# A change to a kernel

A Trainium2 kernel in Tile. Each change is traced through the code before it is run; then its result is given, and at the end why.

## The inputs

From the reference program:

~~~python
D_MODEL = 1024
BATCH = 1
SEQ = 256
DEPTH = 2
HEAD_DIM = 64
DSA_HEADS = 4
DSA_TOPK = 256
IDX_HEADS = 8
IDX_DIM = 32
FOX_HEADS = 6
NSA_HEADS = 6
NSA_KV_GROUPS = 2
NSA_HPG = NSA_HEADS // NSA_KV_GROUPS
NSA_CMP_LEN = 32
NSA_CMP_STRIDE = 16
NSA_SEL_BLOCK = 64
NSA_SEL_N = 16
NSA_WINDOW = 512
NSA_Q_BLOCK = 64
Q_BLOCK = 128
ROPE_THETA = 10000.0
LN_EPS = 1e-5
ALPHA = (2.0 * DEPTH) ** 0.25
BETA = (8.0 * DEPTH) ** -0.25
DSA_W = DSA_HEADS * HEAD_DIM
FOX_W = FOX_HEADS * HEAD_DIM
NSA_W = NSA_HEADS * HEAD_DIM
NSA_KV_W = NSA_KV_GROUPS * HEAD_DIM
MIX_W = DSA_W + FOX_W + NSA_W
IN_WIDTH = sum(w for _, w in IN_SPLITS)
MIX_WIDTH = D_MODEL
CONV_WIDTH = MIX_WIDTH // 2
CONV_GROUPS = 4
CONV_WIN = 31
DN_WIDTH = MIX_WIDTH - CONV_WIDTH
DN_HEADS = 4
DN_HEAD_DIM = DN_WIDTH // DN_HEADS
SHORT_CONV = 4
CHUNK = 64
D_FF_DENSE = 2816
N_EXPERTS = 8
TOP_K = 2
D_FF_EXPERT = 3584
N_DENSE = (DEPTH + 1) // 2
N_MOE = DEPTH // 2
DEEPNORM_ALPHA = (2 * DEPTH) ** 0.25
def setup_inputs(seed=0):
    out = dict(first_inputs(seed))
    for name, value in second_inputs(seed + 1).items():
        if name != "x":
            out[name + "_2"] = value
    return out
def setup_inputs(seed=0):
    import zlib
    import numpy as np
    out = dict(_drawn_inputs(seed))
    spreads = {}
    factors = {'b_ada': 8.0,
     'cmp_pe': 8.0,
     'ln_g': 2.718,
     'ln_b': 2.946,
     'conv_dw_b_2': 5.875,
     'conv_ln_g_2': 5.596,
     'conv_ln_b_2': 7.428,
     'out_norm_g_2': 8.0}
    for name, (base, spread) in spreads.items():
        noise = np.random.default_rng([zlib.crc32(name.encode()), seed]).standard_normal(out[name].shape)
        drawn = base * np.exp(spread * noise) if base else spread * noise
        out[name] = __import__('jax').numpy.asarray(drawn.astype(out[name].dtype))
    for name, factor in factors.items():
        out[name] = (out[name] * factor).astype(out[name].dtype)
    return out
~~~

## The kernel

This version passes the check below. Parts that the changes do not touch are left out, as marked.

~~~python
import math
from contextlib import ExitStack, contextmanager
from itertools import chain, product
import numpy as np
import concourse.bass as bass
import concourse.tile as tile
from concourse import mybir
from concourse._compat import with_exitstack
F32 = mybir.dt.float32
F32R = mybir.dt.float32r
BF = mybir.dt.bfloat16
I32 = mybir.dt.int32
AF = mybir.ActivationFunctionType
ALU = mybir.AluOpType
AX = mybir.AxisListType
PSUM = bass.MemoryType.PSUM
T = 256
D = 1024
KC = 8
UNIT = 2048
ALPHA = 4.0 ** 0.25
LN_EPS = 1e-5
NEG = -1e30
NE = 8
FF = 2816
FFE = 3584
NH = 22
SPLITS = (("dsa_q", 256), ("dsa_k", 64), ("dsa_v", 64), ("idx_q", 256), ("idx_k", 32), ("idx_w", 8),
# ... lines 29 to 31 left out
def _cols():
    at, off = {}, 0
    for name, w in SPLITS:
        at[name] = np.arange(off, off + w)
        off += w
    return at
def _nsa_pairs():
    return np.concatenate([np.concatenate([np.arange(j * 64, j * 64 + 64), np.arange((3 + j) * 64, (3 + j) * 64 + 64)])
                           for j in range(3)])
def _mix_order():
    return np.concatenate([np.arange(256), 640 + _nsa_pairs(), np.arange(256, 640)])
TM = {"R0": ("iq",), "R1": ("dk", "ik", "iw", "ff", "ng", "dv", "pad"), "R2": ("dq",), "R3": ("nq0", "nq1"),
      "R4": ("nq2", "ks"), "R5": ("kw", "vs"), "V0": ("fv0", "fv1"), "V1": ("fv2", "vw")}
WIN_UNITS = (("R1",), ("R0",), ("R2",), ("kc", "vc"), ("g0", "g1"), ("R5",), ("R4",), ("R3",), ("g2", "g3"), ("V1",),
             ("g4", "g5"), ("fk0", "fq0"), ("V0",), ("fk1", "fq1"), ("g6", "g7"), ("fk2", "fq2"))
def _win_cols(n):
    c = _cols()
    if n in TM:
        return np.concatenate([_win_cols(m) for m in TM[n]])
    if n[0] == "g":
        return c["gate"][_mix_order()[int(n[1]) * 128:int(n[1]) * 128 + 128]]
    name = {"iq": "idx_q", "dk": "dsa_k", "ik": "idx_k", "iw": "idx_w", "ff": "fox_f", "ng": "nsa_g", "dv": "dsa_v",
            "dq": "dsa_q", "fv": "fox_v", "fk": "fox_k", "fq": "fox_q", "nq": "nsa_q", "pa": "dsa_v"}.get(n[:2], "nsa_" + n)
    a = c[name]
    if n[:2] == "nq":
        a = a[_nsa_pairs()]
    return a[int(n[2]) * 128:int(n[2]) * 128 + 128] if n[-1].isdigit() else a
DN_FM = ("cv0", "cg0", "cv1", "cg1", "cv2", "cg2", "cv3", "cg3", "k0", "k1", "k2", "k3", "q0", "q1", "q2", "q3",
         "v0", "v1", "v2", "v3")
def _dn_cols(n):
    base = {"cv": 0, "cg": 512, "q": 1024, "k": 1536, "v": 2048, "z": 2560}[n[:-1]]
    return np.arange(base + int(n[-1]) * 128, base + int(n[-1]) * 128 + 128)
LEAD = ("ident", "stri", "iota", "before")
def _consts():
# ... lines 66 to 79 left out
    same = (p[:, None] // 64) == (p[None, :] // 64)
# ... lines 81 to 99 left out
    f["iota"] = np.tile(np.arange(128)[None, :], (128, 1))
# ... lines 101 to 103 left out
    f["before"] = np.tile(lo.reshape(1, 64), (128, 1))
    off, at, parts = 0, {}, []
    for k, v in sorted(f.items(), key=lambda i: i[0] not in LEAD):
        at[k] = (off, v.shape[1])
# ... lines 108 to 110 left out
CONST, CAT = _consts()
NLEAD = sum(CAT[k][1] for k in LEAD)
PC = {}
# ... lines 114 to 120 left out
NPC = _off
def _pack(i):
# ... lines 123 to 126 left out
    rep = lambda v: np.tile(v.reshape(1, -1), (128, 1))
# ... lines 128 to 142 left out
    def fm(w):
        k, n = w.shape
        b = w.reshape(k // 128, 128, n // 128, 128).transpose(1, 2, 0, 3)
        return np.ascontiguousarray(b)
    def tm(w):
        return w.reshape(8, 128, 256).transpose(1, 0, 2).reshape(128, UNIT)
    def km(w):
        return np.ascontiguousarray(w.reshape(-1, 2, 128, 1024).transpose(0, 2, 1, 3)).reshape(-1, 128, UNIT)
    for l in range(2):
        w = a["w_ada"][l]
        ws = w[:, :2048].reshape(8, 128, 4, 2, 256).transpose(3, 0, 2, 1, 4).reshape(8, 8, 128, 256)
        wg = w[:, 2048:].reshape(8, 128, 4, 256).transpose(0, 2, 1, 3).reshape(4, 8, 128, 256)
        w = np.concatenate([ws, wg]).transpose(0, 2, 1, 3)
        out[f"ada{l}"] = np.ascontiguousarray(w).reshape(12, 128, UNIT)
        w = a["w_in"][l]
        us = []
        for u in WIN_UNITS:
            if u[0] in TM:
                us.append(tm(w[:, _win_cols(u[0])]))
            else:
                us.append(fm(w[:, np.concatenate([_win_cols(n) for n in u])]).reshape(128, UNIT))
        out[f"win{l}"] = np.stack(us)
        out[f"wout{l}"] = km(a["w_out"][l][_mix_order()])
        c1 = a["cmp_w1"][l].reshape(2, 2, 16, 64, 64)
        c1 = c1.transpose(1, 3, 0, 2, 4).reshape(128, UNIT)
        out[f"cw1{l}"] = np.ascontiguousarray(c1)
        c2 = a["cmp_w2"][l].transpose(1, 0, 2)
        out[f"cw2{l}"] = np.ascontiguousarray(np.concatenate([c2, c2], 2)).reshape(64, 256)
        w = a["w_in_2"][l]
        us = [tm(w[:, 2560 + 256 * u:2816 + 256 * u]) for u in range(2)]
        us += [fm(w[:, np.concatenate([_dn_cols(DN_FM[2 * u]), _dn_cols(DN_FM[2 * u + 1])])]).reshape(128, UNIT)
               for u in range(10)]
        out[f"din{l}"] = np.stack(us)
# ... lines 176 to 178 left out
    g, u = fm(wg).reshape(128, NH, 1024), fm(wu).reshape(128, NH, 1024)
    out["ffu"] = np.ascontiguousarray(np.stack([g, u], 2).transpose(1, 0, 2, 3)).reshape(NH, 128, UNIT)
    for i in range(2):
        cs = slice(i * 128, i * 128 + 128)
        out["ffu"][i] = tm(np.concatenate([wg[:, cs], wu[:, cs]], 1))
    out["ffd"] = km(a["ffn_w_down_2"][0])
    for n in ("gate", "up"):
        w = a[f"moe_w_{n}_2"][0].reshape(8, 2, 4, 128, 7, 512)
        out["m" + n] = np.ascontiguousarray(w.transpose(0, 4, 1, 3, 2, 5)).reshape(8, 7, 2, 128, UNIT)
    w = a["moe_w_down_2"][0].reshape(8, 7, 2, 2, 128, 1024)
    out["mdown"] = np.ascontiguousarray(w.transpose(0, 1, 2, 4, 3, 5)).reshape(8, 7, 2, 128, UNIT)
    return out
class Net:
    def __init__(self, ctx, tc, d):
        self.tc, self.nc, self.d = tc, tc.nc, d
        nc = self.nc
        pool = lambda n, b, **k: ctx.enter_context(tc.tile_pool(name=n, bufs=b, **k))
# ... lines 196 to 199 left out
        self.px = pool("px", 1)
        self.sm = pool("small", 4)
        self.ps = pool("ps", 1, space=PSUM)
        self.lead = self.cp.tile([128, NLEAD], F32, name="lead")
        self.c = {k: self.lead[:, o:o + w] for k, (o, w) in CAT.items() if k in LEAD}
        self.ident = self.c["ident"]
        self.router = self.cp.tile([128, KC * NE], F32, name="router")
        self.ones = self.cp.tile([128, 128], F32, name="ones")
        self.half = self.cp.tile([128, 1], F32, name="half")
        nc.gpsimd.memset(self.ones, 1.0)
        nc.vector.memset(self.half, -0.5)
    def constants(self, pool):
        nc = self.nc
        self.pre = pool
        self.const = pool.tile([128, CONST.shape[1] - NLEAD], F32, name="const")
        self.pcol = pool.tile([128, NPC], F32, name="pcol")
        self.c.update({k: self.const[:, o - NLEAD:o - NLEAD + w] for k, (o, w) in CAT.items() if k not in LEAD})
        self.pc = {k: self.pcol[:, o:o + w] for k, (o, w) in PC.items()}
        self.identb = pool.tile([128, 128], BF, name="identb")
        self.mask = pool.tile([128, 128], BF, name="mask")
        self.maskc = pool.tile([128, 128], BF, name="maskc")
        self.mean512 = pool.tile([128, 128], F32, name="mean512")
        self.onecol = pool.tile([128, 8, 8], F32, name="onecol")
        self.eps = {}
        for n, v in (("ln", LN_EPS), ("l2", 1e-6)):
            self.eps[n] = pool.tile([128, 1], F32, name="eps_" + n)
# ... lines 226 to 230 left out
    def load_consts(self):
        nc, d = self.nc, self.d
        nc.sync.dma_start(self.const, d["const"][:, NLEAD:])
        nc.sync.dma_start(self.pcol, d["pcol"])
        nc.sync.dma_start(self.router, d["router"])
        nc.vector.tensor_copy(self.identb, self.ident)
        nc.vector.tensor_copy(self.mask, self.c["causal"])
        nc.vector.tensor_copy(self.maskc, self.c["cneg"])
    @contextmanager
    def ahead(self, n):
        tc = self.tc
        p = tc.cur_priority
        tc.cur_priority = max(0, p - n)
        yield
        tc.cur_priority = p + 1
    @contextmanager
    def lane(self, name, base):
        tc = self.tc
        p = tc.cur_priority
        tc.cur_priority = max(self.lanes.get(name, 0), base)
        yield
        self.lanes[name] = tc.cur_priority
        tc.cur_priority = p
    def onehot(self, r):
        return self.ident[:, r:r + 1].to_broadcast([128, 128])
    def psum(self, tag="mm"):
        return self.ps.tile([128, 512], F32, name=tag, tag=tag, bufs={"mm": 4, "s": 2}.get(tag, 1))
    def raw_unit(self, src):
        spare = bool(self.spare)
        r = self.spare.pop(0) if spare else None
        if r is None:
            r = self.raw.tile([128, UNIT], F32, name="raw")
        i = self.nc.sync.dma_start(r, src)
        self.after(i, self.load if spare else None)
        self.load = i
        return r
    def after(self, ins, prev):
        if prev is not None:
            info = mybir.DependencyInfo(mybir.DependencyClass.NoSync, mybir.DependencyReason.DATA)
            self.tc.add_manual_dep(ins.ins, prev.ins.name, info, reason="order")
    def weights(self, src, ahead=3000, hold=None, scale=None, pieces=(0,)):
        nc = self.nc
        with self.ahead(ahead):
# ... lines 274 to 277 left out
            h = self.whi.tile([128, UNIT], F32R, name="whi")
            lo = self.wlo.tile([128, UNIT], F32R, name="wlo")
            for i in pieces:
                v = slice(i * UNIT // len(pieces), (i + 1) * UNIT // len(pieces))
                a = nc.scalar.copy(h[:, v], r[:, v])
                b = nc.vector.tensor_tensor(lo[:, v], r[:, v], h[:, v].bitcast(F32), op=ALU.subtract)
# ... lines 284 to 286 left out
    def fm_chunk(self, out, h, lo, xh, xl, off, kcs, start=True, stop=True):
        nc = self.nc
        n = len(kcs)
        for i, k in enumerate(kcs):
            w = h[:, off + i * 128:off + i * 128 + 128]
            nc.tensor.matmul(out, w, xh[:, k], start=start and i == 0, stop=False)
            nc.tensor.matmul(out, w, xl[:, k], start=False, stop=False)
        for i, k in enumerate(kcs):
            nc.tensor.matmul(out, lo[:, off + i * 128:off + i * 128 + 128], xh[:, k], start=False,
                             stop=stop and i == n - 1)
    def fm_pair(self, src, xh, xl, tag="mm"):
        h, lo = self.weights(src)
        ps = self.psum(tag).rearrange("p (c t) -> p c t", c=2)
        for c in range(2):
            self.fm_chunk(ps[:, c], h, lo, xh, xl, c * 1024, range(KC))
        return ps
    def tm_first(self, srcs, xh, xl):
        w = [self.weights(s, hold=(None, None)) for s in srcs]
        ps = [self.psum().rearrange("p (b n) -> p b n", b=2) for _ in srcs]
        for tb in range(2):
            for (h, lo), p in zip(w, ps):
                self.tm_block(p[:, tb], h, lo, xh, xl, tb, True)
        return ps
    def tm_block(self, out, h, lo, xh, xl, tb, follow=False):
        nc = self.nc
        ts = slice(tb * 128, tb * 128 + 128)
        n = 0
        for a, b in ((xh, h), (xh, lo), (xl, h)) if follow else ((xh, h), (xl, h), (xh, lo)):
            for k in range(KC):
                nc.tensor.matmul(out, a[:, k, ts], b[:, k * 256:k * 256 + 256], start=n == 0, stop=n == 3 * KC - 1)
                n += 1
    def tm_unit(self, src, xh, xl, tag="mm"):
        h, lo = self.weights(src)
        ps = self.psum(tag).rearrange("p (b n) -> p b n", b=2)
        for tb in range(2):
            self.tm_block(ps[:, tb], h, lo, xh, xl, tb)
        return ps
    def onto(self, ps, w, yh, yl, j, tb, c, last):
        nc = self.nc
        ts = slice(tb * 128, tb * 128 + 128)
        h, lo = w
        mm = lambda a, b, end=False: nc.tensor.matmul(ps, a, b, start=False, stop=end, skip_group_check=True)
        for i in range(2):
            k, cs = 2 * j + i, slice(i * 1024 + c * 512, i * 1024 + c * 512 + 512)
            mm(yh[:, k, ts], h[:, cs])
            mm(yh[:, k, ts], lo[:, cs])
            mm(yl[:, k, ts], h[:, cs], last and i == 1)
# ... lines 334 to 341 left out
        def add(js):
            for j in js:
                w = self.weights(srcs[j], scale=scale)
                for tb in range(2):
                    for c in range(2):
                        self.onto(ps[tb][c], w, yh, yl, j, tb, c, False)
        def end(js, then):
            w = [self.weights(srcs[j], scale=scale) for j in js]
            for tb in range(2):
                for c in range(2):
                    for j, wj in zip(js, w):
                        self.onto(ps[tb][c], wj, yh, yl, j, tb, c, j == js[-1])
                then(tb, ps[tb])
        return add, end
    def parts(self):
        return (self.xp.tile([128, KC, T], F32R, name="xhi", tag="xhi"),
                self.xp.tile([128, KC, T], F32R, name="xlo", tag="xlo"))
    def split(self, xh, xl, v):
        a = self.nc.scalar.copy(xh, v)
        self.nc.vector.tensor_tensor(xl, v, xh.bitcast(F32), op=ALU.subtract)
        return a
    def rstd(self, out, var):
        return self.nc.gpsimd.tensor_tensor(out, var, self.half[:, 0:1].to_broadcast([128, var.shape[1]]), op=ALU.pow)
    def stats(self, parts, eps):
        nc = self.nc
        st = self.sm.tile([128, 2, 6], F32, name="bst")
        for c in range(2):
            nc.vector.bn_stats(st[:, c], parts[c])
        mv = self.sm.tile([128, 2], F32, name="mv")
        nc.vector.bn_aggr(mv, st)
        nc.vector.tensor_scalar(mv[:, 1:2], mv[:, 1:2], eps, None, op0=ALU.add)
        self.pow = self.rstd(mv[:, 1:2], mv[:, 1:2])
        return mv
    def norm(self, g, b, mod=None, into=None, whole=False):
        nc = self.nc
        x = self.px.tile([128, KC, T], F32, name="x", tag="x")
        xh, xl = (None, None) if whole else into or self.parts()
        def block(tb, ps):
            ts = slice(tb * 128, tb * 128 + 128)
            with self.ahead(6000):
                mv = self.stats(ps, LN_EPS / ALPHA ** 2)
                tr = []
                for c in range(2):
                    n = self.xp.tile([128, 512], F32, name="n", tag="sq", bufs=2)
# ... lines 386 to 390 left out
                def out(to, c, g, b, on_act):
                    for k in range(4):
                        q = 4 * c + k
                        o = to[:, q, ts] if to.shape[1] == KC else to[:, k]
                        gq, bq = g[:, q:q + 1], b[:, q:q + 1]
                        if on_act:
                            r = nc.scalar.activation(o, tr[c][:, k], AF.Identity, scale=gq, bias=bq)
                        else:
                            r = nc.vector.tensor_scalar(o, tr[c][:, k], gq, bq, op0=ALU.mult, op1=ALU.add)
                    return r
# ... lines 401 to 406 left out
                for c in range(2):
                    cs = slice(4 * c, 4 * c + 4)
                    if mod:
                        u = self.xp.tile([128, 4, 128], F32, name="u", tag="sq", bufs=2)
# ... lines 411 to 420 left out
    def ada(self, l):
        nc = self.nc
        cols = self.pre.tile([128, 16], F32, name=f"ada{l}")
        self.adac[l] = cols
        for first, n0, n in ((True, 0, 2), (False, 8, 1)):
# ... lines 426 to 437 left out
            if not first:
                self.grow[l] = row = self.pre.tile([128, 256], F32, name=f"grow{l}")
                b = self.xp.tile([128, 256], F32, name="bgate", tag="sq", bufs=2)
# ... lines 441 to 444 left out
            row = self.xp.tile([128, 512], F32, name="adarow", tag="sq", bufs=2)
# ... lines 446 to 453 left out
        if l:
            m = self.pre.tile([128, 16], F32, name="mod")
# ... lines 456 to 461 left out
    def rope(self, out, ps, hd, rep=1):
# ... lines 463 to 467 left out
        t = self.hw.tile([128, 2, 256], F32, name="t", tag="tmp", bufs=3)[:, :, :n]
        a = out if rep == 1 else self.hw.tile([128, 2, 256], F32, name="t", tag="tmp", bufs=3)[:, :, :n]
# ... lines 470 to 480 left out
    def turn(self, x, chunks=2):
        o = self.psum("s").rearrange("p (c t) -> p c t", c=2)
        for c in range(chunks):
            for tb in range(2):
                self.nc.tensor.transpose(o[:, c, tb * 128:tb * 128 + 128], x[:, tb, c * 128:c * 128 + 128], self.ident)
        return o
    def attend(self, o, q, kp, vs, bias=None, first=True, last=True, cum=None, gate=None):
        nc = self.nc
        pt = self.hw.tile([128, 2, 384], F32, name="pt", tag="pt")
        for tb in range(2):
            K = 128 * (tb + 1)
# ... lines 492 to 501 left out
            st = self.sm.tile([128, 6], F32, name="st")
            nc.vector.tensor_reduce(st[:, 0:2], s, axis=AX.X, op=ALU.max, negate=True)
            p = self.hw.tile([128, 2, K], F32, name="p", tag=f"p{tb}", bufs=2)
# ... lines 505 to 522 left out
    def hybrid(self, l, x, xh, xl):
        with ExitStack() as es:
            self.hw = es.enter_context(self.tc.tile_pool(name=f"hw{l}", bufs=1))
            return self._hybrid(l, x, xh, xl)
    def zero_tiles(self):
        hw = self.hw
        zero = lambda t: self.after(self.nc.gpsimd.memset(t, 0.0), self.hold[2])
        self.kp = {}
        self.ikp = hw.tile([128, 4, T], F32, name="ikp", tag="ikp")
        self.cumt = hw.tile([128, T], F32, name="cumt")
        zero(self.ikp)
        zero(self.cumt)
        for n in ("dk", "ks", "kw", "fk0", "fk2"):
            self.kp[n] = t = hw.tile([128, 2, T], F32, name="kp_" + n)
# ... lines 537 to 539 left out
    def _hybrid(self, l, x, uh, ul):
        nc, d, hw = self.nc, self.d, self.hw
        self.zero_tiles()
        sg = self.xp.tile([128, KC, T], F32, name="sg", tag="z")
        vs, vw = (hw.tile([128, 2, 128], F32, name=n) for n in ("vs", "vw"))
        vf = hw.tile([128, 2, 384], F32, name="vf")
        r1 = hw.tile([128, 2, 96], F32, name="r1")
        q = {}
        def qtile(n):
            q[n] = hw.tile([128, T], F32, name="q_" + n, tag="q", bufs=7)
            return q[n]
        cw2 = hw.tile([64, 2, 128], F32, name="cw2")
        nc.gpsimd.dma_start(cw2, d[f"cw2{l}"].rearrange("p (s o) -> p s o", s=2))
        mh = hw.tile([128, KC, T], F32R, name="mh")
        ml = hw.tile([128, KC, T], F32R, name="ml")
        def mixed(o, c):
            m = hw.tile([128, T], F32, name="m", tag="m")
            nc.vector.scalar_tensor_tensor(m, o, 0.5, sg[:, c], op0=ALU.mult, op1=ALU.mult)
            nc.scalar.copy(mh[:, c], m)
            nc.vector.tensor_tensor(ml[:, c], m, mh[:, c].bitcast(F32), op=ALU.subtract)
        vcol = lambda v, o: (lambda kb: v[:, kb, o:o + 64])
        def key(n, src):
            nc.scalar.activation(self.kp[n][0:64, 0], src[0:64], AF.Copy, scale=0.125)
            nc.scalar.activation(self.kp[n][64:128, 1], src[64:128], AF.Copy, scale=0.125)
        def dsa(c):
            o = self.psum("o")[:, :T]
            self.attend(o, q[f"dq{c}"], self.kp["dk"], [vcol(r1, 32)] * 2, self.dsab)
            mixed(o, c)
        def fox(c):
            o = self.psum("o")[:, :T]
            self.attend(o, q[f"fq{c}"], self.kp[f"fk{c}"], [vcol(vf, 128 * c + 64 * a) for a in range(2)], cum=2 * c)
            mixed(o, 5 + c)
        def nsa(j):
            o = self.psum("o")[:, :T]
            nc.tensor.matmul(o, self.vcb[0:30], self.pct[0:30, j], start=True, stop=False, skip_group_check=True)
            gate = lambda b: self.gates[:, :, 6 * b + j:6 * b + j + 4:3]
            self.attend(o, q[f"rq{j}"], self.kp["ks"], [vcol(vs, 64 * a) for a in range(2)], first=False, last=False,
                        gate=gate(1))
            self.attend(o, q[f"rq{j}"], self.kp["kw"], [vcol(vw, 64 * a) for a in range(2)], first=False, gate=gate(2))
            mixed(o, 2 + j)
        def rotated(n=256):
            return hw.tile([128, 2, 256], F32, name="rot", tag="rot", bufs=2)[:, :, :n]
        def raw_queries(ps, names):
            t = rotated(128 * len(names))
            nc.scalar.copy(t, ps[:, :, :128 * len(names)])
            o = self.turn(t, len(names))
            for c, n in enumerate(names):
                nc.scalar.copy(qtile(n), o[:, c])
        first = self.tm_first([d[f"win{l}"][u] for u in range(2)], uh, ul)
        for ui, names in enumerate(WIN_UNITS):
# ... lines 590 to 600 left out
            if n[0] == "g":
                c = int(n[1])
                th = hw.tile([128, 2, 256], F32, name="th", tag="tmp", bufs=3)
# ... lines 604 to 659 left out
            elif n == "V1":
# ... lines 661 to 664 left out
                G = hw.tile([128, D], F32, name="G", tag="ikp")
# ... lines 666 to 684 left out
    def small_tm(self, l, v):
        nc, hw = self.nc, self.hw
        self.iw = hw.tile([128, 2, 8], F32, name="iw")
        nc.vector.tensor_scalar(self.iw, v[:, :, 0:8], 8.0 ** -0.5, None, op0=ALU.mult)
        self.gates = hw.tile([128, 2, 18], F32, name="gates")
        nc.scalar.activation(self.gates, v[:, :, 14:32], AF.Tanh, scale=0.5)
        nc.vector.tensor_scalar(self.gates, self.gates, 0.5, 0.5, op0=ALU.mult, op1=ALU.add)
        f = hw.tile([128, 2, 6], F32, name="f")
        nc.vector.tensor_tensor(f, v[:, :, 8:14], self.pc["b_f", l][:, None].to_broadcast([128, 2, 6]), op=ALU.add)
        e = hw.tile([128, 2, 6], F32, name="fe")
# ... lines 695 to 704 left out
    def index(self, iq0, iq1):
        nc, hw = self.nc, self.hw
        self.dsab = []
        acc = []
        for tb in range(2):
            K = 128 * (tb + 1)
            a = hw.tile([128, K], F32, name=f"isc{tb}")
            for c, iq in enumerate((iq0, iq1)):
                for g in range(tb + 1):
# ... lines 714 to 716 left out
                    r = hw.tile([128, 512], F32, name="relu", tag="tmp", bufs=3)
# ... lines 718 to 728 left out
        with self.lane("topk", self.tc.cur_priority + 600):
            for r in range(8):
                for tb in range(2):
                    m8 = self.sm.tile([128, 8], F32, name="m8")
                    nc.vector.max(m8, acc[tb])
                    nc.vector.match_replace(acc[tb], m8, acc[tb], -3e38)
            for tb in range(2):
                K = 128 * (tb + 1)
                b = hw.tile([128, K], BF, name=f"dsab{tb}")
# ... lines 738 to 742 left out
    def compress(self, l, kc, vc, cw1, cw2):
        nc, hw = self.nc, self.hw
        cmp = hw.tile([128, 2, 2, T], F32, name="cmp", tag="ikp")
        for s, src in enumerate((kc, vc)):
# ... lines 747 to 759 left out
            h = hw.tile([64, 30], F32, name=f"ch{s}")
# ... lines 761 to 763 left out
            if s == 0:
                nc.tensor.matmul(ps2[:, 0:30], cw2[:, 0], h, start=True, stop=True)
                self.kcb = hw.tile([128, 30], F32, name="kcb")
                nc.vector.scalar_tensor_tensor(self.kcb, ps2[:, 0:30], 0.0625, self.c["bdk"], op0=ALU.mult, op1=ALU.mult)
            else:
                nc.tensor.matmul(ps2[0:30, 0:128], h, cw2[:, 1], start=True, stop=True)
                self.vcb = hw.tile([32, 128], F32, name="vcb")
                nc.vector.scalar_tensor_tensor(self.vcb[0:30], ps2[0:30, 0:128], 0.5, self.c["bdv"][0:30], op0=ALU.mult,
                                               op1=ALU.mult)
    def cmp_scores(self, nq):
        nc, hw = self.nc, self.hw
# ... lines 775 to 778 left out
        e = hw.tile([128, 2, 6, 15], F32, name="ce")
        m = hw.tile([128, 2, 6], F32, name="cm")
# ... lines 781 to 796 left out
        self.pct = hw.tile([32, 3, T], F32, name="pct")
# ... lines 798 to 804 left out
    def mixer(self, l, x, xh, xl, whole=False):
        with ExitStack() as es:
            self.hw = es.enter_context(self.tc.tile_pool(name=f"dw{l}", bufs=1))
            return self._mixer(l, x, xh, xl, whole)
    def _mixer(self, l, x, xh, xl, whole):
        nc, d, hw, pc, tc = self.nc, self.d, self.hw, self.pc, self.tc
        base = tc.cur_priority
        src = d[f"din{l}"]
        cpad = hw.tile([128, 4, 30 + T], F32, name="cpad")
        nc.gpsimd.memset(cpad[:, :, 0:30], 0.0)
        dba = hw.tile([128, KC * 8], F32, name="dba")
        nc.gpsimd.dma_start(dba, d[f"dba{l}"])
        bah, bal = (hw.tile([128, KC * 8], F32R, name=n) for n in ("bah", "bal"))
        self.split(bah, bal, dba)
        zg = hw.tile([128, 2, 512], F32, name="zg")
# ... lines 820 to 824 left out
        for c in range(4):
            ps = self.fm_pair(src[2 + c], xh, xl)
            th = hw.tile([128, T], F32, name="th", tag="c1", bufs=4)
# ... lines 828 to 831 left out
        cacc = hw.tile([128, 4, T], F32, name="cacc")
# ... lines 833 to 840 left out
        qk = hw.tile([128, 4, 2, T], F32, name="qk")
        vf = hw.tile([128, 4, T], F32, name="vf", tag="vf")
        ssp = self.psum("t")
        def short(n, ps):
            h = int(n[1])
            pad = hw.tile([128, 4 + T], F32, name="pad", tag="pad", bufs=3)
# ... lines 847 to 849 left out
            acc = hw.tile([128, T], F32, name="sacc", tag="c1", bufs=4)
# ... lines 851 to 858 left out
            sq = hw.tile([128, T], F32, name="sq1", tag="c1", bufs=4)
            nc.scalar.activation(sq, t, AF.Square)
            i = (0 if n[0] == "k" else 4) + h
            nc.tensor.matmul(ssp[0:8, 0:T], self.onecol[:, i], sq, start=i == 0, stop=i == 7, skip_group_check=True)
        for u in range(6, 12):
            ps = self.fm_pair(src[u], xh, xl)
            for c in range(2):
                short(DN_FM[2 * u - 4 + c], ps[:, c])
            if u == 8:
# ... lines 868 to 872 left out
                ba8 = hw.tile([8, T], F32, name="ba8")
                nc.scalar.copy(ba8, pb[0:8, 0:T])
                pb = self.psum("o")
                ba = hw.tile([128, 2, 8], F32, name="ba")
# ... lines 877 to 880 left out
        def joined():
            add, end = self.project(d[f"dout{l}"], yh, yl, x)
            with self.lane("fill", base + 20000):
                self.conv_norm(l, cacc, yh, yl)
                add((0, 1))
            return end
# ... lines 887 to 890 left out
    def conv_norm(self, l, a, yh, yl):
        nc, hw, pc = self.nc, self.hw, self.pc
# ... lines 893 to 897 left out
        for c in range(0, 4, 2):
            sq = self.xp.tile([128, 2, T], F32, name="sq", tag="sq", bufs=2)
            nc.scalar.activation(sq, a[:, c:c + 2], AF.Square)
            for j in range(2):
                nc.tensor.matmul(var[:, :T], self.mean512, sq[:, j], start=c + j == 0, stop=c + j == 3)
        rs = hw.tile([128, T], F32, name="crs", tag="c1", bufs=4)
        nc.scalar.activation(rs, var[:, :T], AF.Ln, bias=self.eps["ln"])
# ... lines 905 to 910 left out
    def softplus_neg(self, out, tmp, x, sign):
        nc = self.nc
        nc.scalar.activation(tmp, x, AF.Abs)
        nc.scalar.activation(tmp, tmp, AF.Exp, scale=-1.0)
        nc.scalar.activation(tmp, tmp, AF.Ln, bias=1.0)
        nc.vector.tensor_scalar(out, x, sign, 0.0, op0=ALU.mult, op1=ALU.min)
        nc.vector.tensor_tensor(out, out, tmp, op=ALU.subtract)
    def delta(self, l, ba, ssp, qk, vf, zg, yh, yl, joined):
        nc, hw, pc = self.nc, self.hw, self.pc
        self.tc.keep_in_program_order(nc.scalar.preload_act_table_set("natural_log_exp_and_others"))
        t4 = lambda n: hw.tile([128, 2, 4], F32, name=n)
        lb, tmp, g, sp = t4("lb"), t4("tmp4"), t4("g4"), t4("sp4")
        self.softplus_neg(lb, tmp, ba[:, :, 0:4], 1.0)
        at = t4("at")
        nc.vector.tensor_tensor(at, ba[:, :, 4:8], pc["dt", l][:, None].to_broadcast([128, 2, 4]), op=ALU.add)
        self.softplus_neg(sp, tmp, at, -1.0)
        al = hw.tile([128, 4], F32, name="al")
        nc.scalar.activation(al, pc["a_log", l], AF.Exp)
        nc.vector.tensor_tensor(g, sp, al[:, None].to_broadcast([128, 2, 4]), op=ALU.mult)
        ss8 = hw.tile([8, T], F32, name="ss8")
# ... lines 931 to 938 left out
        G = t4("G")
        nc.vector.tensor_copy(G, p[:, 0:8].rearrange("p (b h) -> p b h", b=2))
        glc = hw.tile([128, 4, 4], F32, name="glc")
        nc.vector.tensor_copy(glc, p[:, 8:24].rearrange("p (n h) -> p n h", n=4))
        egl = hw.tile([128, 4, 4], F32, name="egl")
        nc.scalar.activation(egl, glc, AF.Exp)
        gl = t4("gl")
        for c in range(2):
            r = slice(64 * c, 64 * c + 64)
            nc.vector.tensor_copy(gl[r], glc[r, c:4:2])
        lr = hw.tile([128, 2, 8], F32, name="lr")
        nc.vector.tensor_scalar(lr, p[:, 32:48].rearrange("p (b n) -> p b n", b=2), -0.5, None, op0=ALU.mult)
        lk, lq = lr[:, :, 0:4], lr[:, :, 4:8]
        fr = hw.tile([128, 2, 12], F32, name="fr")
# ... lines 953 to 960 left out
        nc.vector.tensor_scalar(kbg, kbg, -1.0, None, op0=ALU.mult)
        nc.vector.tensor_tensor(kde, cb, gl, op=ALU.add)
        nc.scalar.activation(kde, kde, AF.Exp)
        nc.scalar.activation(beta, lb, AF.Exp)
        frt = hw.tile([128, T], F32, name="frt")
# ... lines 966 to 970 left out
        kbd = self.xp.tile([128, 2, 2, 4, 128], F32, name="kbd", tag="z")
        kb, kd = kbd[:, 0], kbd[:, 1]
        vb = hw.tile([128, 2, 4, 128], F32, name="vb")
# ... lines 974 to 984 left out
        LT = hw.tile([128, 2, 4, 128], F32, name="LT", tag="LT")
        AT = hw.tile([128, 2, 4, 128], F32, name="AT", tag="vf")
        for h in range(4):
# ... lines 988 to 992 left out
            E = hw.tile([128, 2, 2, 128], F32, name="E", tag="E", bufs=2)
# ... lines 994 to 1006 left out
        X, XT = {}, {}
        for tb in range(2):
            CT = hw.tile([128, 4, 128], F32, name="CT", tag="CT", bufs=2)
            nc.vector.tensor_tensor(CT, LT[:, tb], bc(lv[:, 0]), op=ALU.mult)
            XT[tb] = hw.tile([128, 4, 128], F32, name="XT", tag=f"XT{tb}", bufs=2)
# ... lines 1012 to 1015 left out
            X[tb] = hw.tile([128, 4, 128], F32, name="X", tag=f"X{tb}", bufs=2)
            nc.scalar.copy(X[tb].rearrange("p h c -> p (h c)"), p)
        for v in range(1, 6):
            for tb in range(2):
                CT = hw.tile([128, 4, 128], F32, name="CT", tag="CT", bufs=2)
# ... lines 1021 to 1024 left out
                Y = hw.tile([128, 4, 128], F32, name="Y", tag="Y", bufs=2)
# ... lines 1026 to 1029 left out
                if v < 5:
# ... lines 1031 to 1033 left out
                    Xn = hw.tile([128, 4, 128], F32, name="X", tag=f"X{tb}", bufs=2)
                    nc.vector.tensor_tensor(Xn, X[tb], pw.rearrange("p (h c) -> p h c", h=4), op=ALU.subtract)
                    X[tb] = Xn
                XTn = hw.tile([128, 4, 128], F32, name="XT", tag=f"XT{tb}", bufs=2)
                nc.vector.tensor_tensor(XTn, XT[tb], pz.rearrange("p (h c) -> p h c", h=4), op=ALU.subtract)
                XT[tb] = XTn
        wT = hw.tile([128, 2, 4, 128], F32, name="wT", tag="LT")
# ... lines 1041 to 1046 left out
        S = None
        for n in range(4):
# ... lines 1049 to 1056 left out
            if n % 2 == 0:
                vn = hw.tile([128, 4, 128], F32, name="vn", tag="X0", bufs=2)
# ... lines 1059 to 1070 left out
            if n < 3:
                Sn = hw.tile([128, 4, 128], F32, name="S", tag="X1", bufs=2)
# ... lines 1073 to 1078 left out
                S = Sn
            if n % 2 == 0:
                continue
            ms = self.sm.tile([128, 4], F32, name="ms")
            sq = hw.tile([128, 4, 128], F32, name="osq", tag="Y", bufs=2)
            pov = po.rearrange("p (h c) -> p h c", h=4)
            for h in range(4):
                nc.scalar.activation(sq[:, h], pov[:, h], AF.Square, accum_out=ms[:, h:h + 1])
            nc.vector.tensor_scalar(ms, ms, ALPHA ** 2 / 128, ALPHA ** 2 * 1e-6, op0=ALU.mult, op1=ALU.add)
            self.rstd(ms, ms)
            og = hw.tile([128, 4, 128], F32, name="og", tag="CT", bufs=2)
# ... lines 1090 to 1100 left out
    def ffn(self, x, xh, xl):
        with ExitStack() as es:
            self.hw = es.enter_context(self.tc.tile_pool(name="ff", bufs=1))
            nc, d, hw = self.nc, self.d, self.hw
            hh = hw.tile([128, NH, T], F32R, name="hh")
            hl = hw.tile([128, NH, T], F32R, name="hl")
            def act(g, u):
                s = hw.tile([128, 2, 128], F32, name="s", tag="s", bufs=2)
                nc.scalar.activation(s, g, AF.Silu)
                h = hw.tile([128, 2, 128], F32, name="h", tag="h", bufs=2)
                nc.vector.scalar_tensor_tensor(h, s, 1.0 / ALPHA, u, op0=ALU.mult, op1=ALU.mult)
                return h
            for i, ps in enumerate(self.tm_first([d["ffu"][i] for i in range(2)], xh, xl)):
                h = act(ps[:, :, 0:128], ps[:, :, 128:256])
                p = self.psum("t")[:, :T]
                for tb in range(2):
                    nc.tensor.transpose(p[:, tb * 128:tb * 128 + 128], h[:, tb], self.ident)
                self.split(hh[:, i], hl[:, i], p)
            for i in range(2, NH):
                ps = self.fm_pair(d["ffu"][i], xh, xl).rearrange("p c (b t) -> p c b t", b=2)
                h = act(ps[:, 0], ps[:, 1])
                self.split(hh[:, i], hl[:, i], h.rearrange("p b t -> p (b t)"))
            block, st = self.norm(self.pc["lnf_g", 0], self.pc["lnf_b", 0])
            add, end = self.project(d["ffd"], hh, hl, x)
            add(range(10))
            end((10,), block)
            return st
    def moe(self, x, out):
        with ExitStack() as es:
            self.hw = es.enter_context(self.tc.tile_pool(name="moe", bufs=1))
            self._moe(x, out)
    def _moe(self, x, out):
        nc, d, hw, tc = self.nc, self.d, self.hw, self.tc
        room = ((hw, "oht", 1), (hw, "my", 1), (hw, "gh", 2), (hw, "gl", 2), (self.xp, "xlo", 1))
        self.spare = [None] * 4 + [p.tile([128, UNIT], F32, name="spare", tag=t, bufs=b) for p, t, b in room]
        y = self.xp.tile([128, 2, D], F32, name="y", tag="xhi")
        xh = self.xp.tile([128, 2, D], F32R, name="xth", tag="z")
        xl = hw.tile([128, 2, D], F32R, name="xtl")
        lg, sel, slot = (hw.tile([128, 2, 8], F32, name=n) for n in ("lg", "sel", "slot"))
        oh = hw.tile([128, 2, NE, 128], F32R, name="oh", tag="oh")
        rt = self.router.rearrange("p (k e) -> p k e", k=KC)
        bf = self.c["before"].rearrange("p (a b) -> p a b", a=8)
        at = self.psum("t")
        hold = self.hold
        for tb in range(2):
            ts = slice(tb * 128, tb * 128 + 128)
            with self.ahead(5000):
                p = self.psum("o")
                for k in range(KC):
                    nc.tensor.matmul(p[:, 0:8], x[:, k, ts], rt[:, k], start=k == 0, stop=k == KC - 1)
                nc.vector.tensor_copy(lg[:, tb], p[:, 0:8])
                le = lg[:, tb, :, None].to_broadcast([128, 8, 8])
                lo = lg[:, tb, None].to_broadcast([128, 8, 8])
                m, m2 = (self.sm.tile([128, 8, 8], F32, name=n, bufs=1) for n in ("cmpm", "cmpm2"))
                nc.vector.tensor_tensor(m2, lo, le, op=ALU.is_equal)
                nc.vector.tensor_tensor(m2, m2, bf, op=ALU.mult)
                nc.vector.tensor_tensor(m, lo, le, op=ALU.is_gt)
                nc.vector.tensor_tensor(m, m, m2, op=ALU.add)
                nc.vector.tensor_reduce(sel[:, tb], m, axis=AX.X, op=ALU.add)
                nc.vector.tensor_scalar(sel[:, tb], sel[:, tb], 1.5, None, op0=ALU.is_lt)
                o = at[:, 8 * tb:8 * tb + 8]
                if tb:
                    nc.tensor.matmul(o, self.ones, sel[:, 0], start=True, stop=False)
                nc.tensor.matmul(o, self.c["stri"], sel[:, tb], start=tb == 0, stop=True)
                nc.vector.tensor_scalar(slot[:, tb], sel[:, tb], -1e4, 1e4, op0=ALU.mult, op1=ALU.add)
                nc.vector.tensor_tensor(slot[:, tb], slot[:, tb], o, op=ALU.add)
                for e in range(2):
                    b = nc.vector.tensor_scalar(oh[:, tb, e], self.c["iota"], slot[:, tb, e:e + 1], None, op0=ALU.is_equal)
                for c in range(2):
                    p = self.psum()
                    for k in range(4):
                        nc.tensor.transpose(p[:, k * 128:k * 128 + 128], x[:, 4 * c + k, ts], self.ident)
                    cs = slice(c * 512, c * 512 + 512)
                    self.split(xh[:, tb, cs], xl[:, tb, cs], p)
                    nc.scalar.copy(y[:, tb, cs], p)
        def places(oh, slot, es):
            for e in es:
                for tb in range(2):
                    nc.vector.tensor_scalar(oh[:, tb, e], self.c["iota"], slot[:, tb, e:e + 1], None, op0=ALU.is_equal)
        def back(oh, dt):
            ohf = oh.bitcast(F32) if dt is F32R else oh
            oht = hw.tile([128, NE, T], dt, name="oht", tag="oht")
            for e in range(0, NE, 2):
                p = self.psum("o")
                for i in range(2):
                    for tb in range(2):
                        nc.tensor.transpose(p[:, i * 256 + tb * 128:i * 256 + tb * 128 + 128], ohf[:, tb, e + i], self.ident)
                nc.scalar.copy(oht[:, e:e + 2], p.rearrange("p (e t) -> p e t", e=2))
            return oht
        def gather(e, tag="o", low=nc.vector.tensor_copy):
            gh = hw.tile([128, KC, 256], F32R, name="gh", tag="gh", bufs=2)
            gl = hw.tile([128, KC, 256], F32R, name="gl", tag="gl", bufs=2)
            for k in range(0, KC, 2):
                for src, dst, ev in ((xh, gh, nc.scalar.copy), (xl, gl, low)):
                    p = self.psum(tag)
                    for i in range(2):
# ... lines 1197 to 1200 left out
            self.hold = a, self.hold[1], None
            return gh, gl
        early = [(None, hold[1]), (None, b), (None, b)]
        with self.ahead(5000):
            G = {0: gather(0, "mm", nc.scalar.copy)}
        nc.tensor.matmul(at[:, 16:24], self.ones, sel[:, 0], start=True, stop=False)
        nc.tensor.matmul(at[:, 16:24], self.ones, sel[:, 1], start=False, stop=True)
        mc = hw.tile([128, 1], F32, name="mc")
        nc.vector.tensor_reduce(mc, at[:, 16:24], axis=AX.X, op=ALU.max)
        mci = hw.tile([128, 1], I32, name="mci")
        nc.vector.tensor_copy(mci, mc)
        self.spare += [self.px.tile([128, UNIT], F32, name="spare", tag="x")] + [None] * 8
        mx = hw.tile([128, 2], F32, name="mx")
        nc.vector.tensor_reduce(mx, lg, axis=AX.X, op=ALU.max)
        comb = hw.tile([128, 2, 8], F32, name="comb")
# ... lines 1216 to 1223 left out
        H, YD, PP = {}, {}, {}
        def proj(e, b, n):
            gh, gl = G[e // 2]
            es = slice((e % 2) * 128, (e % 2) * 128 + 128)
            p = self.psum()
            for hf in range(2):
                h, lo = self.weights(d[n][e, b, hf], hold=early.pop(0), pieces=range(4)) if early else self.weights(d[n][e, b, hf])
                for i in range(4):
                    k, cs = hf * 4 + i, slice(i * 512, i * 512 + 512)
                    nc.tensor.matmul(p, gh[:, k, es], h[:, cs], start=k == 0, stop=False)
                    nc.tensor.matmul(p, gl[:, k, es], h[:, cs], start=False, stop=False)
                for i in range(4):
                    k, cs = hf * 4 + i, slice(i * 512, i * 512 + 512)
                    nc.tensor.matmul(p, gh[:, k, es], lo[:, cs], start=False, stop=k == KC - 1)
            PP[e, b, n] = p
        def act(e, b):
            sg = self.xp.tile([128, 512], F32, name="msg", tag="sq", bufs=2)
            nc.scalar.activation(sg, PP.pop((e, b, "mgate")), AF.Silu)
            nc.vector.tensor_tensor(sg, sg, PP.pop((e, b, "mup")), op=ALU.mult)
            H[e, b] = sg
        def turn(e, b):
            sg = H.pop((e, b))
            pt = self.psum("t")
            for i in range(4):
                nc.tensor.transpose(pt[:, i * 128:i * 128 + 128], sg[:, i * 128:i * 128 + 128], self.ident)
            hh = hw.tile([128, 512], F32R, name="mhh", bufs=2)
            hl = hw.tile([128, 512], F32R, name="mhl", bufs=2)
            nc.scalar.copy(hh, pt)
            nc.vector.tensor_tensor(hl, pt, hh.bitcast(F32), op=ALU.subtract)
            H[e, b] = hh, hl
        def down(e, b):
# ... lines 1255 to 1266 left out
                        if part == 0:
                            nc.tensor.matmul(yd[c], hh[:, fs], h[:, ws], start=b == 0 and f == 0, stop=False)
                            nc.tensor.matmul(yd[c], hl[:, fs], h[:, ws], start=False, stop=False)
                        else:
                            nc.tensor.matmul(yd[c], hh[:, fs], lo[:, ws], start=False, stop=b == 6 and f == 3)
            if b < 6:
                return
            my = hw.tile([128, 2, 2, 512], F32R, name="my", tag="my")
            for c in range(2):
                yh, yl = my[:, c, 0], my[:, c, 1]
                self.split(yh, yl, yd[c])
                H[e, "y", c] = yh, yl
        def scatter(e, tags="oooo"):
            for c in range(2):
                yh, yl = H.pop((e, "y", c))
                for tb in range(2):
                    p = self.psum(tags[2 * c + tb])
                    o = oht[:, e, tb * 128:tb * 128 + 128]
                    nc.tensor.matmul(p, o, yh, start=True, stop=False)
                    nc.tensor.matmul(p, o, yl, start=False, stop=True)
                    cs = slice(c * 512, c * 512 + 512)
                    nc.vector.scalar_tensor_tensor(y[:, tb, cs], p, comb[:, tb, e:e + 1], y[:, tb, cs], op0=ALU.mult,
                                                   op1=ALU.add)
        blocks = [(e, b) for e in range(NE) for b in range(7)]
        for n, (e, b) in enumerate(blocks):
            if n == 2:
                oht = back(oh, F32R)
            proj(e, b, "mgate")
            if n:
                turn(*blocks[n - 1])
            proj(e, b, "mup")
            act(e, b)
            if n:
                down(*blocks[n - 1])
            if b == 1 and e:
                scatter(e - 1)
            if b == 3 and e % 2 and e + 1 < NE:
                G[e // 2 + 1] = gather(e + 1)
            if n == len(blocks) - 4:
                gb = self.rows()
        with self.ahead(4000):
            turn(*blocks[-1])
        down(*blocks[-1])
        scatter(NE - 1, ("t", "o", "s", "s"))
        with tc.issue_after(self.load.ins):
            most = nc.values_load(mci[0:1, 0:1], min_val=0, max_val=T)
        with tc.If(most > 128):
            slot2 = hw.tile([128, 2, 8], F32, name="slot2")
            nc.vector.tensor_scalar(slot2, slot, -128.0, None, op0=ALU.add)
            oh = hw.tile([128, 2, NE, 128], F32, name="oh", tag="oh")
            places(oh, slot2, range(NE))
            self.overflow(oh, back(oh, F32), comb, xh, xl, y)
        self.final(y, gb, out)
    def rows(self):
        nc = self.nc
        r = self.px.tile([1, 2, D], F32, name="rows", tag="x")
        nc.sync.dma_start(r, self.d["rows"][None])
        gb = self.xp.tile([128, 2, D], F32, name="gb", tag="xlo")
        for i, c in product(range(2), range(2)):
            p = self.psum("o")
            nc.tensor.matmul(p, self.ones[0:1], r[:, i, c * 512:c * 512 + 512], start=True, stop=True)
            nc.scalar.copy(gb[:, i, c * 512:c * 512 + 512], p)
        return gb
    def overflow(self, oh, oht, comb, xh, xl, y):
        nc, d, hw = self.nc, self.d, self.hw
        for e in range(NE):
            xe = hw.tile([128, KC, 128], F32, name="xe", tag="gh", bufs=2)
# ... lines 1334 to 1342 left out
            for b in range(7):
                pp = []
                for n in ("mgate", "mup"):
                    p = self.psum()
                    for hf in range(2):
                        w = self.raw.tile([128, UNIT], F32, name="raw")
# ... lines 1349 to 1353 left out
                sg = self.xp.tile([128, 512], F32, name="msg", tag="sq", bufs=2)
# ... lines 1355 to 1359 left out
                hT = self.xp.tile([128, 512], F32, name="ohT", tag="sq", bufs=2)
                nc.scalar.copy(hT, pt)
                for hf in range(2):
                    w = self.raw.tile([128, UNIT], F32, name="raw")
# ... lines 1364 to 1370 left out
            for c in range(2):
                ye = self.xp.tile([128, 512], F32, name="oye", tag="sq", bufs=2)
                nc.scalar.copy(ye, yd[c])
                for tb in range(2):
                    p = self.psum()
                    nc.tensor.matmul(p, oht[:, e, tb * 128:tb * 128 + 128], ye, start=True, stop=True)
                    cs = slice(c * 512, c * 512 + 512)
                    nc.vector.scalar_tensor_tensor(y[:, tb, cs], p, comb[:, tb, e:e + 1], y[:, tb, cs], op0=ALU.mult,
                                                   op1=ALU.add)
    def final(self, y, gb, out):
        nc, d, hw = self.nc, self.d, self.hw
        for tb in range(2):
            mv = self.stats([y[:, tb, c * 512:c * 512 + 512] for c in range(2)], LN_EPS / ALPHA ** 2)
            for c in range(2):
                cs = slice(c * 512, c * 512 + 512)
                o = hw.tile([128, 512], F32, name="fo", tag=("gh", "gl")[c], bufs=2)
                nc.vector.scalar_tensor_tensor(o, y[:, tb, cs], mv[:, 0:1], gb[:, 0, cs], op0=ALU.subtract, op1=ALU.mult)
                nc.vector.scalar_tensor_tensor(o, o, mv[:, 1:2], gb[:, 1, cs], op0=ALU.mult, op1=ALU.add)
                nc.sync.dma_start(out[tb * 128:tb * 128 + 128, cs], o)
def net(tc, d, out, stop=6, x0=0):
    with ExitStack() as ctx:
        n = Net(ctx, tc, d)
        nc = tc.nc
        n.adac, n.grow, n.mod, n.steps, n.hold, n.lanes, n.spare, n.load = {}, {}, None, None, (None,) * 3, {}, [], None
        x = n.px.tile([128, KC, T], F32, name="x", tag="x")
        n.xp = ctx.enter_context(tc.tile_pool(name="xp", bufs=1))
        with tc.tile_pool(name="pre", bufs=1) as pre:
            n.constants(pre)
            if x0 < 2:
                n.crep = pre.tile([128, KC, 32], F32, name="crep")
# ... lines 1401 to 1415 left out
            for k in range(0, KC, 2):
                v = x[:, k:k + 2]
                if x0 < 2:
                    a = n.adac[x0]
                    v = n.xp.tile([128, 2, T], F32, name="u", tag="sq", bufs=2)
# ... lines 1421 to 1434 left out
def kernel(**inputs):
    import concourse.bacc as _bacc
    from concourse.bass_utils import run_bass_kernel_spmd as _run
    arrays = _pack(inputs)
    nc = _bacc.Bacc("TRN2", target_bir_lowering=False, num_devices=1)
    d = {n: nc.dram_tensor(f"in_{n}_dram", a.shape, F32, kind="ExternalInput").ap() for n, a in arrays.items()}
    out = nc.dram_tensor("out_0_dram", (T, D), F32, kind="ExternalOutput").ap()
    with tile.TileContext(nc) as tc:
        net(tc, d, out)
    r = _run(nc, [{f"in_{n}_dram": a for n, a in arrays.items()}], core_ids=[0])
    return r.results[0]["out_0_dram"].reshape(1, T, D)
~~~

## The check

Each version is built for the chip and then run in the instruction-level simulator with its race detector on. The run must end, and the outputs must be finite and agree with the reference within bounds. A version can fail by a data race, a semaphore race, a deadlock, NaN or inf, wrong values, a read of memory that it has not written, or a refusal by the build. The simulator fills memory that was never written with NaN and refuses most reads of bytes that still belong to an earlier tile. Tile gives a tile its slot at its first write; tiles of one tag take their slots in the order in which the code first writes them, while other ready work may be reordered; a deadlock over slots is found when the kernel is built. The race detector takes semaphore waits and drains, with what follows from them, as order. Queue order serves between TensorE's matmuls and transposes, except in the row-tile case below; on another engine it does not order a compute instruction's write after an earlier compute instruction's read, whatever the distance. It also counts as data races, when nothing orders them, two engines on one PSUM bank and 32-partition quadrant, reads included; two matmuls from different row tiles of one tiling mode into one bank and quadrant; and two Pool instructions in which different Q7 cores both read or both write the same 16 partitions, the cores being counted from each operand's start partition. A wait on an engine's compute instruction covers its earlier compute instructions. Most reads of SBUF or PSUM bytes last written under another tensor's name are refused, padding included.

## Change 1, to the kernel above

~~~diff
--- before.py
+++ after.py
@@ -1131,8 +1131,10 @@
             self._moe(x, out)
     def _moe(self, x, out):
         nc, d, hw, tc = self.nc, self.d, self.hw, self.tc
-        room = ((hw, "oht", 1), (hw, "my", 1), (hw, "gh", 2), (hw, "gl", 2), (self.xp, "xlo", 1))
-        self.spare = [None] * 4 + [p.tile([128, UNIT], F32, name="spare", tag=t, bufs=b) for p, t, b in room]
+        room = [p.tile([128, UNIT], F32, name="spare", tag=t, bufs=b) for p, t, b in
+                ((hw, "room0", 1), (hw, "oht", 1), (hw, "room1", 1), (hw, "my", 1), (hw, "gh", 2), (hw, "gl", 2),
+                 (self.xp, "xlo", 1))]
+        self.spare = [None] * 4 + room[2:] + room[:2]
         y = self.xp.tile([128, 2, D], F32, name="y", tag="xhi")
         xh = self.xp.tile([128, 2, D], F32R, name="xth", tag="z")
         xl = hw.tile([128, 2, D], F32R, name="xtl")
@@ -1151,7 +1153,7 @@
                 nc.vector.tensor_copy(lg[:, tb], p[:, 0:8])
                 le = lg[:, tb, :, None].to_broadcast([128, 8, 8])
                 lo = lg[:, tb, None].to_broadcast([128, 8, 8])
-                m, m2 = (self.sm.tile([128, 8, 8], F32, name=n, bufs=1) for n in ("cmpm", "cmpm2"))
+                m, m2 = (self.xp.tile([128, 8, 8], F32, name="m", tag="sq", bufs=2) for _ in range(2))
                 nc.vector.tensor_tensor(m2, lo, le, op=ALU.is_equal)
                 nc.vector.tensor_tensor(m2, m2, bf, op=ALU.mult)
                 nc.vector.tensor_tensor(m, lo, le, op=ALU.is_gt)
@@ -1289,7 +1291,7 @@
                                                    op1=ALU.add)
         blocks = [(e, b) for e in range(NE) for b in range(7)]
         for n, (e, b) in enumerate(blocks):
-            if n == 2:
+            if n == 4:
                 oht = back(oh, F32R)
             proj(e, b, "mgate")
             if n:
~~~

### Trace

1. The diff, hunk by hunk.
 - `room` becomes a list of seven [128, 2048] F32 tiles. Tags `room0` and `room1` are new in pool `moe`. `self.spare` is four `None`, then room1, my, gh, gl, xlo, room0, oht.
 - `m` and `m2` move from pool `small` (`cmpm`, `cmpm2`) to pool `xp`, tag `sq`, bufs 2.
 - `oht = back(oh, F32R)` moves from block 2 to block 4.
 - Left out in part: `__init__` (raw, whi and wlo pools), `weights`, `down`, `gather`, `norm`.

2. Order of pops. Each `raw_unit` call pops one entry. No `weights` call is printed between the list and `self.spare += [x] + [None] * 8`, so the whole list is 4 None, seven rooms, x, 8 None. Block 0: mgate and mup take the four None. Block 1: mgate takes room1 and my, mup takes gh and gl, and `down` of block 0, with two units per block in `mdown`, takes xlo and room0. Block 2: mgate takes oht and x.

3. Would `back` write tag `oht` before the spare of that tag? The tag has one slot. The spare is popped eleventh, in block 2's mgate. Counting `proj` alone, twelve pops are over before block 3 ends, so the result does not rest on the hidden part of `down`. `back` at n == 4 comes after that pop, and for the slot its `nc.scalar.copy(oht[:, e:e + 2], ...)` waits only for the two readers of the spare unit. At n == 2 the order would have been reversed; the third hunk prevents that.

4. Is `oht` ready when it is read? The first reader is `scatter(e - 1)` at `b == 1 and e`, which is n == 8. `back` writes all eight experts in pairs at n == 4. `oh` keeps its tile until then; its tag is taken again only inside `tc.If`.

5. Other spare tags. `gather(0)` writes gh and gl before the loop, so it takes one slot of each and the spare in block 1 takes the other. The next gather is at n == 10, after the spare's readers in block 1. `my` is next written after block (0, 6). `xlo` returns in `rows` at n == 52, and so does x of px. The spare x now loads at the twelfth pop; router matmuls and transposes read x earlier in the code, and no later load feeds them.

6. Could the NoSync chain in `self.after(i, self.load if spare else None)` close a cycle? Each load that pops an entry of the list is placed after the earlier load. Slot waits point at mixer readers, the router matmuls and transposes that read x, `gather(0)`, or earlier units' split. None of these printed producers needs a later load, so the chain runs forward.

7. PSUM for the moved `back`: it uses tag `o`, one slot, in code order between the router matmuls and the scatter of n == 8. `proj` uses `mm` and `turn` uses `t`. No accumulation into `o` stays open across block 4 in the printed lines.

8. `m` and `m2` in `sq`. The slots are 2048 bytes; each tile is 8·8·4 = 256. `m2` is written first by `is_equal`, then scaled, then `m` by `is_gt`, then added, then reduced. Two live tiles, two slots. Earlier `n` tiles of the norm need only their own consumers; `msg` comes after. At tb = 1 the slots come free from the add and the reduce. Every byte read was written under the same name, and both operands are SBUF on the Vector engine.

9. Space, in bytes per partition, in the moe phase. Pool moe: xtl 8192, oh 8192, oht 8192, my 8192, gh 16384, gl 16384, mhh and mhl 8192, rooms 16384, small ones about 416: 90528. xp: 24576 + 4096 = 28672. px 8192. Constants about 2592. small about 768 after losing 512. Sum about 130752. The Trainium skill (SBUF page) gives about 208 KiB usable, which leaves about 82,000 bytes, room for ten 8192-byte buffers (81920) with little over. The buffer counts of raw, whi and wlo are hidden, so the total cannot be formed. The removed 512 bytes are consistent with a tight fit, yet this stays the open risk.

10. Rooms `room0` and `room1` are written whole by `dma_start(r, src)` before the split reads them, and nothing else uses those tags.

11. Forecast: no fault found. The riskiest access is the write of `oht` by `back` over the slot of the late spare, closed by `if n == 4:`. The remaining doubt is a refusal for space.

Verdict before the run: it passes the check (chance of passing: 82 in 100).

### Result

The version passed the check.

## Why change 1 passed

A near version deadlocked:

~~~text
DeadlockException: Deadlock detected!
Tile spare_9744 (needed by I-10155, InstDMACopy from kernel.py::263) is waiting for a slot of tag 'oht' of pool 'moe' (bufs=1); all of that tag's slots are held by oht_10129.
If the tiles on a line above must be live at the same time, raise bufs= for their tag or give some of them another tag.
  line 1444, in kernel: with tile.TileContext(nc) as tc:
~~~

From that version to this one:

~~~diff
--- before.py
+++ after.py
@@ -1292,5 +1292,5 @@
         blocks = [(e, b) for e in range(NE) for b in range(7)]
         for n, (e, b) in enumerate(blocks):
-            if n == 2:
+            if n == 4:
                 oht = back(oh, F32R)
             proj(e, b, "mgate")
~~~

The weak place is tag `oht`, one slot with two writers: the spare load and the tile of `back`. Tile grants slots in the order of the first writes in the code.

The new list, `[None] * 4 + room[2:] + room[:2]`, puts that spare eleventh. Block 0 pops four, and block 1 pops four in `proj` and two in `down(*blocks[n - 1])` (`mdown` has two units per block). The eleventh pop therefore falls in block 2's `proj(e, b, "mgate")`. With `if n == 4:`, `back` writes `oht` after that load, and for the slot needs only the unit's readers to finish.

The near version kept `if n == 2:`, which runs `back` just before that pop. Its message says that `spare_9744` waits for tag `oht` while `oht_10129` holds the slot. That tile is read until `scatter(NE - 1, ...)`, and the scatters need weights from later blocks, loaded in order behind the blocked load. The message names both tiles; the path through the scatters is read from the code.

The kernel before the change was safe with `if n == 2:` because `oht` led its `room`: the fifth pop, in block 1.

The deciding rule, slots in order of first write, is a stated Tile rule, and the message confirms it.

On a chip. No chip run of this version is shown, and a pass in the simulator leaves that open.

The trace in hindsight. Steps 2 and 3 decided it: the spare of `oht` is the eleventh pop, in block 2's mgate, and `back` at n == 4 follows it. Step 3 also named the reversed order at n == 2, which the near version's message confirms.

Recounted: four pops of `None`, then ten by the end of block 1, and `proj` alone makes twelve by the end of block 2. Step 9's sum of 130752 also recomputes.

The pass settles the open doubt on space, since the build accepted the two added rooms. Steps 2, 6, 7 and 9 partly rested on left-out lines: the body of `weights`, of `down`, and the buffer counts of raw, whi and wlo.

To carry over. When a list of borrowed buffers is lengthened or reordered, recount at which loop trip each entry is popped, and check that its load is still written before the long-lived tile that shares its single-slot tag.
